# A change to a kernel

A Trainium2 kernel in raw Bass. Each change is traced through the code before it is run; then its result is given, and at the end why.

## The inputs

From the reference program:

~~~python
D_MODEL = 1024
BATCH = 1
SEQ = 256
DEPTH = 1
D_MIX = D_MODEL
ATTN_WIDTH = D_MIX // 2
CONV_WIDTH = D_MIX - ATTN_WIDTH
N_HEADS = 8
HEAD_DIM = ATTN_WIDTH // N_HEADS
CONV_KERNEL = 31
MOBA_BLOCK = 256
MOBA_TOPK = 3
Q_CHUNK = 64
ROPE_THETA = 10000.0
D_FF = -(-8 * D_MODEL // (3 * 256)) * 256
EPS = 1e-6
D_IN = 3 * ATTN_WIDTH + 2 * CONV_WIDTH
DEPTH_2 = 2
CHUNK = 64
Q_BLOCK = 128
N_MIXERS = 2
N_HEADS_2 = 16
HEAD_DIM_2 = 64
D_ATT = N_HEADS_2 * HEAD_DIM_2
SSM_GROUP = 16
D_SSM = D_MODEL
N_GROUPS = D_SSM // SSM_GROUP
STATE = 64
_FF_RAW = -(-8 * D_MODEL // 3)
D_FF_2 = -(-_FF_RAW // 256) * 256
N_FOX = (DEPTH_2 + 1) // 2
N_S5 = DEPTH_2 // 2
DT_MIN = 1e-3
DT_MAX = 1e-1
_drawn_inputs = setup_inputs
def setup_inputs(seed=0):
    out = dict(first_inputs(seed))
    for name, value in second_inputs(seed + 1).items():
        if name != "x":
            out[name + "_2"] = value
    return out
def setup_inputs(seed=0):
    import zlib
    import numpy as np
    out = dict(_drawn_inputs(seed))
    spreads = {}
    factors = {'norm1_g': 3.243,
     'glu_b': 3.31,
     'q_norm_g': 8.0,
     'k_norm_g': 8.0,
     'conv_ln_g': 3.288,
     'conv_ln_b': 3.356,
     'norm2_g': 2.704,
     'fox_q_gain_2': 4.9,
     'fox_k_gain_2': 4.862,
     's5_lam_re_2': 200.0,
     'mix_post_gain_2': 12.055,
     'ffn_pre_gain_2': 7.476,
     'ffn_post_gain_2': 42.208,
     's5_log_dt_2': 54.784,
     's5_lam_im_2': 50.032,
     's5_b_re_2': 64.0,
     's5_b_im_2': 64.0,
     's5_c_re_2': 64.0,
     's5_c_im_2': 64.0}
    for name, (base, spread) in spreads.items():
        noise = np.random.default_rng([zlib.crc32(name.encode()), seed]).standard_normal(out[name].shape)
        drawn = base * np.exp(spread * noise) if base else spread * noise
        out[name] = jnp.asarray(drawn.astype(out[name].dtype))
    for name, factor in factors.items():
        out[name] = (out[name] * factor).astype(out[name].dtype)
    return out
~~~

## The kernel

This version passes the check below. Parts that the changes do not touch are left out, as marked.

~~~python
import math
from contextlib import ExitStack
import numpy as np
import concourse.bass as bass
from concourse import mybir
F32 = mybir.dt.float32
F32R = mybir.dt.float32r
BF16 = mybir.dt.bfloat16
ACT = mybir.ActivationFunctionType
ALU = mybir.AluOpType
AX = mybir.AxisListType
P = 128
TOK = 256
RT = TOK // P
D = 1024
KT = D // P
DFF = 2816
FT = DFF // P
FP = FT // 2
EPS = 1e-6
HD = 64
H1 = 8
H2 = 16
# ... lines 24 to 29 stand in the diff
SC = 16
T = 8
NCH = TOK // T
GB = 4
NBLK = NG // GB
UNIT = 2048
RAW = 4
RING = 2
NEG = -3.0e38
NORMS = ("n1", "q", "k", "ln", "f1", "fp", "blk0", "blk1", "blk2", "blk3", "pm0", "f2", "pf0", "s", "pm1", "f3", "pf1")
NORM_COUNTS = {st: 1 if st in ("q", "k", "ln") or st[:3] == "blk" else RT for st in NORMS}
class Program:
    def __init__(self, nc, ctx, io):
        self.nc, self.ctx, self.io = nc, ctx, io
# ... lines 44 to 46 left out
    KINDS = {
# ... lines 48 to 52 left out
        "head_sums": (("q", "k", "ln", "blk0", "blk1", "blk2", "blk3"), 1),
# ... lines 54 to 60 left out
        "probs": (("a1", "a2"), {"a1": 2 * H1, "a2": 2 * H2}), "max": (("a1", "a2"), {"a1": 2 * H1, "a2": 2 * H2}),
        "scores": (("a1", "a2"), {"a1": H1, "a2": H2}), "turned": (("a1", "a2"), {"a1": H1, "a2": H2}),
        "pt": (("a1", "a2"), {"a1": H1, "a2": H2}), "out": (("a1", "a2"), {"a1": H1, "a2": H2}),
        "heads_in": (("a1", "a2"), {"a1": H1, "a2": H2}), "heads_out": (("a1", "a2"), {"a1": H1, "a2": H2}),
# ... lines 65 to 74 left out
    def sem(self, name):
        shared, _ = self.resolve(name)
        if shared not in self.sems:
            self.sems[shared] = self.ctx.enter_context(self.nc.semaphore(shared))
        return self.sems[shared]
    def past(self, name, value):
        return self.sem(name), self.resolve(name)[1] + value
    def plan_units(self):
# ... lines 83 to 108 left out
        feature_pairs("u", w_in, 3 * AW, 4)
        half_k("q", w_in, 0, 1)
        half_k("k", w_in, AW, 1)
        half_k("v", w_in, 2 * AW, 1)
# ... lines 113 to 115 left out
        for name, c0 in (("fox", D), ("q0", 0), ("v0", 2 * D), ("k1", D + 512), ("q1", 512), ("v1", 2 * D + 512),
# ... lines 117 to 121 left out
        feature_pairs("glu", io["s5_w_glu_2"][0], 0, 4)
        k_pairs("o3", io["s5_w_out_2"][0], 4)
        ffn("f3", io["ffn_w_gate_2"][1], io["ffn_w_up_2"][1], io["ffn_w_down_2"][1])
    def place(self):
# ... lines 126 to 139 left out
        self.actH = fixed("actH", [P, KT, TOK], F32R)
        self.actL = fixed("actL", [P, KT, TOK], F32R)
# ... lines 142 to 145 left out
        self.ident = fixed("ident", [P, P], F32)
        self.ones = fixed("ones", [P, P], F32)
# ... lines 148 to 151 left out
        self.vectors = fixed("vectors", [P, VCOLS + TAPS * 4], F32)
        self.vec, self.taps = self.vectors[:, 0:VCOLS], self.vectors[:, VCOLS:]
# ... lines 154 to 156 left out
        self.ss = fixed("ss", [P, 16], F32)
# ... lines 158 to 163 left out
        self.nmax, self.rsum, self.rinv = (fixed(n, [P, RT, H2], F32) for n in ("nmax", "rsum", "rinv"))
# ... lines 165 to 178 left out
        pen = Pen(P0, W0)
# ... lines 180 to 184 left out
        pen = Pen(W0)
# ... lines 186 to 190 left out
        pen = Pen(W0)
# ... lines 192 to 194 left out
        self.atmp, self.atmp2 = pen("atmp", [P, NG, 4]), pen("atmp2", [P, NG, 4])
        pen = Pen(self.where["postgain0"], self.where["postgain0"] + 8192)
        self.lamdt = pen("s5_lamdt", [P, 3, NG])
        self.small = {n: self.lamdt[:, i] for i, n in enumerate(("LR", "LI", "ldt"))}
        self.small |= {n: pen("s5_" + n, [P, NG]) for n in
                      ("dt lr th k t thr ab sh tt lrc lrb eb r1 r2 den rden em ar ai nre zr zi "
                       "m1").split()}
        pen = Pen(R0, P0)
        self.hpad = pen("hpad", [P, 4, TAPS - 1 + TOK])
        self.cacc = pen("cacc", [P, 4, TOK])
        self.csig = pen("csig", [P, 4, TOK])
        self.qn, self.kn = pen("qn", [P, RT, AW]), pen("kn", [P, RT, AW])
        self.vn = pen("vn", [P, RT, AW])
        self.qt, self.kt1 = pen("qt1", [HD, H1, TOK]), pen("kt1", [HD, H1, TOK])
# ... lines 209 to 215 stand in the diff
        self.rope = at("rope", [P, RT, 2, HD], F32, self.where["pt1"] + 2048)
        self.diag = at("diag", [P, 2 * P], F32, self.where["p1"])
        self.rtmp = at("rtmp", [P, AW], F32, self.where["p1"])
        self.rtmp2 = at("rtmp2", [P, AW], F32, self.where["pt1"])
        pen = Pen(R0, P0)
        self.gH, self.gL = pen("gH", [P, FT, TOK], F32R), pen("gL", [P, FT, TOK], F32R)
        self.sg = pen("sg", [P, 2 * TOK])
        self.prod = pen("prod", [P, 2 * TOK])
        pen = Pen(R0)
        AUG = HD + 2
        self.qa, self.ka = pen("qa", [P, RT, H2, AUG]), pen("ka", [P, RT, H2, AUG])
        self.va = pen("va", [P, RT, D])
        self.ga = pen("ga", [P, RT, D])
        self.qt2, self.kt2 = pen("qt2", [AUG, H2, TOK]), pen("kt2", [AUG, H2, TOK])
# ... lines 230 to 235 left out
        self.fT = at("fT", [H2, TOK], F32, self.where["p2"])
        pen = Pen(R0)
# ... lines 238 to 246 left out
        self.sgT, self.yoT = (at(n, [P, KT, TOK], F32, R0 + 8192 * i) for i, n in enumerate(("sgT", "yoT")))
        self.yoH, self.yoL = (at(n, [P, KT, TOK], F32R, R0 + 8192 * i) for i, n in ((2, "yoH"), (3, "yoL")))
        self.ygT = at("ygT", [P, KT, TOK], F32, self.where["Uall"])
# ... lines 250 to 256 left out
        self.ps = ctx.enter_context(nc.psum_tensor("ps", [P, 8, 512], F32))
# ... lines 258 to 270 left out
    def split_high(self, act, n0, it=0):
# ... lines 272 to 275 left out
        act.activation(self.whi[:, n0 % RING, :], self.wraw[:, n0 % RAW, :], ACT.Copy).then_inc(self.hi_done, 1)
# ... lines 277 to 281 left out
    def mm_features(self, pe, n0, bank, it=0, ready=None, order=range(KT)):
        pe.wait_ge(self.lo_done, n0 + 4 * it + 1)
        s = n0 % RING
        for f in range(2):
            out = self.ps[:, bank, f * TOK:(f + 1) * TOK]
# ... lines 287 to 314 left out
    def mm_k_pair(self, pe, n0, base, xh, xl, k0, kn, waits=(), step=1, first=None):
# ... lines 316 to 319 left out
        for k, r in order:
# ... lines 321 to 323 left out
            h, l = xh[:, k0 + k, r * P:(r + 1) * P], xl[:, k0 + k, r * P:(r + 1) * P]
            w = [[t[:, s, k * 1024 + c * 512:k * 1024 + (c + 1) * 512] for c in range(2)]
                 for t in (self.whi, self.wlo)]
            st, sp_ = k0 + k == 0, k0 + k == kn - 1
# ... lines 328 to 336 left out
    def tp_spot(self, kt, banks):
        b, h = banks[kt % len(banks)], kt // len(banks)
        return self.ps[:, b, h * TOK:(h + 1) * TOK]
    def keep_warm(self, pe, bank, count=WARM):
        for _ in range(count):
            pe.matmul(self.ps[:, bank, :].rearrange("p (a b) -> p a b", a=4), self.identb[:],
                      self.identb[:].unsqueeze(1).to_broadcast([P, 4, P]), start=True, stop=True)
    def pe_turn(self, pe, st, banks, n=KT, scaled=True):
        def one(kt, r):
# ... lines 346 to 349 left out
            return pe.transpose(out, self.nat[:, r, cols], self.ident[:])
# ... lines 351 to 363 left out
    def act_turn(self, act, st, banks, n=KT, gain=None):
        for kt in range(n):
            act.wait_ge(*self.past(st + "_transposed", kt + 1))
            g = 1.0 if gain is None else self.vec[:, gain + kt:gain + kt + 1]
            act.activation(self.actH[:, kt, :], self.tp_spot(kt, banks), ACT.Copy, scale=g)\
               .then_inc(self.sem(st + "_high_ready"), 1)
    def dve_turn(self, dve, st, banks, n=KT, gain=None):
        for kt in range(n):
# ... lines 372 to 375 left out
            else:
                i = dve.scalar_tensor_tensor(self.actL[:, kt, :], self.tp_spot(kt, banks),
                                             self.vec[:, gain + kt:gain + kt + 1], hi, ALU.mult, ALU.subtract)
            i.then_inc(self.sem(st + "_act_ready"), 1)
    def act_squares(self, act, st, src, r, *ready):
        act.wait_ge(*ready)
        act.activation(self.nat[:, r, :], src, ACT.Square, accum_out=self.ss[:, r:r + 1])\
# ... lines 383 to 390 left out
    def pool_rstd(self, pool, st, mean_of, ready, cols=None):
        for i, c in enumerate((slice(0, 1), slice(1, 2)) if cols is None else (slice(0, cols),)):
            rs = self.rs[:, c]
            pool.wait_ge(*self.past(ready, i + 1))
            pool.tensor_scalar(rs, self.ss[:, c], 1.0 / mean_of, EPS, ALU.mult, ALU.add)\
                .then_inc(self.sem(st + "_var"), 1)
            pool.wait_ge(*self.past(st + "_var", i + 1))
            pool.tensor_tensor(rs, rs, self.mhalf[:, c], ALU.pow).then_inc(self.sem(st + "_rstd"), 1)
    def dve_scale(self, dve, st):
        for r in range(RT):
            dve.wait_ge(*self.past(st + "_rstd", r + 1))
            dve.tensor_scalar(self.rdiag[:, r, :], self.ident[:], self.rs[:, r:r + 1], None, ALU.mult)\
# ... lines 403 to 405 left out
    def dve_postnorm(self, dve, st, base, gain, gain_ready, gain_value):
        dve.wait_ge(*self.past(gain_ready, gain_value))
        g = gain[:].rearrange("p (a b) -> p a b", a=2)
        for r in range(RT):
# ... lines 410 to 414 left out
            dve.scalar_tensor_tensor(self.x[:, r, :], self.nat[:, r, :], self.rs[:, r:r + 1], self.x[:, r, :],
                                     ALU.mult, ALU.add).then_inc(self.sem(st + "_x_ready"), 1)
# ... lines 417 to 426 left out
    def act_pair(self, act, st, n0, a, f0, it=0, f_step=0):
# ... lines 428 to 436 left out
        act.activation(dst, self.prod[:].rearrange("p (a b) -> p a b", a=2), ACT.Copy)\
# ... lines 438 to 495 left out
    def pool_prep(self, pool, b0, it=0, step=0):
# ... lines 497 to 504 left out
        def times(out, f, w, n):
            return pool.tensor_tensor(out, f[:, g, :].unsqueeze(3).to_broadcast([P, GB, n, SC]),
                                      w[:, g, :].unsqueeze(2).to_broadcast([P, GB, n, SC]), ALU.mult)
# ... lines 508 to 513 left out
        pool.tensor_tensor(r, r, t[:, :, 0:T, :], ALU.add).then_inc(done, 1)
# ... lines 515 to 518 left out
        pool.tensor_tensor(o, o, t[:], ALU.add).then_inc(done, 1)
    def pe_prep(self, pe, a, b0, it=0, step=0):
# ... lines 521 to 526 left out
        for i in range(GB):
            last = pe.transpose(self.ps[:, a + 2, i * P:(i + 1) * P],
                                self.rtb[:, s, i, :, :].rearrange("p t c -> p (t c)"), self.ident[:])
# ... lines 530 to 535 left out
    def act_prep(self, act, a, b0, it=0, step=0):
# ... lines 537 to 541 left out
        act.activation(self.rsb[:, s], self.ps[:, a + 2, :].rearrange("p (i c) -> p i c", i=GB), ACT.Copy)\
           .then_inc(self.sem("prep_rout"), 1)
        act.wait_ge(*self.past("prep_kmul", b + 1))
        act.activation(self.ksb[:, s, P:2 * P], self.ps[:, a + 3, 0:P], ACT.Copy)\
# ... lines 546 to 554 left out
    def pe_attention(self, pe, st, heads, qt, kt, v, p, pt, sb, tb, o_at, between=None):
# ... lines 556 to 567 left out
        def turn(h):
# ... lines 569 to 571 left out
            for i in range(3):
                last = pe.transpose(self.ps[:, tb[h % 2], i * P:(i + 1) * P], p[:, h % 2, i * P:(i + 1) * P],
                                    self.ident[:])
# ... lines 575 to 596 left out
    def act_attention(self, act, st, h, p, rsum, nmax, sb):
# ... lines 598 to 600 left out
        for r in range(RT):
            c0, nk = (0, P) if r == 0 else (P, 2 * P)
            act.activation(p[:, h % 2, c0:c0 + nk], self.ps[:, sb[h % 2], c0:c0 + nk], ACT.Exp,
                           bias=nmax[:, r, h:h + 1], accum_out=rsum[:, r, h:h + 1])\
               .then_inc(self.sem(st + "_probs"), 1)
    def dve_attention(self, dve, st, heads, pt, nmax, sb, tb, between=None):
        h0, h1 = heads
        for h in range(h0, h1 + 1):
            if h < h1:
                dve.wait_ge(*self.past(st + "_scores", h + 1))
                for r in range(RT):
                    c0, nk = (0, P) if r == 0 else (P, 2 * P)
                    dve.reduce_max(nmax[:, r, h:h + 1], self.ps[:, sb[h % 2], c0:c0 + nk], AX.X, negate=True)\
                       .then_inc(self.sem(st + "_max"), 1)
            if h > h0:
                g = h - 1
                dve.wait_ge(*self.past(st + "_turned", g + 1))
                if g >= 2:
                    dve.wait_ge(*self.past(st + "_out", g - 1))
                dve.tensor_copy(pt[:, g % 2, :], self.ps[:, tb[g % 2], 0:384]).then_inc(self.sem(st + "_pt"), 1)
            if between:
                between(h)
    def pe_heads(self, pe, st, src, heads, ready, value, banks, first_fill):
        pe.wait_ge(*self.past(ready, value))
        w = src.shape[-1]
        for f in range((heads[1] - heads[0]) // 2):
# ... lines 627 to 629 left out
            for i in range(2):
                for r in range(RT):
                    c = (2 * i + r) * P
                    last = pe.transpose(self.ps[0:w, banks[n % 2], c:c + P], src[:, r, heads[0] + 2 * f + i, :],
                                        self.ident[:])
            last.then_inc(self.sem(st + "_heads_in"), 1)
    def act_heads(self, act, st, dst, heads, banks, first_fill):
        w = dst.shape[0]
        for f in range((heads[1] - heads[0]) // 2):
# ... lines 639 to 641 left out
            act.activation(dst[:, h:h + 2, :], self.ps[0:w, banks[n % 2], :].rearrange("p (h t) -> p h t", h=2),
                           ACT.Copy).then_inc(self.sem(st + "_heads_out"), 1)
class Chain:
    def __init__(self, eng, sem):
        self.eng, self.sem, self.n = eng, sem, 0
# ... lines 647 to 650 left out
    def wait(self, n=None):
# ... lines 652 to 655 left out
def pool_constants(m, pool):
    c = Chain(pool, m.sem("pool_chain"))
    for t, v in ((m.ident, 0.0), (m.ones, 1.0), (m.tri, 1.0), (m.swap, 0.0), (m.identb, 0.0), (m.maskb, 0.0),
                 (m.mhalf, -0.5), (m.halfpi, math.pi / 2), (m.hpad[:, :, 0:TAPS - 1], 0.0)):
# ... lines 660 to 664 left out
    select(m.ident[:], ALU.not_equal, 1.0, 0, -1, 1)
# ... lines 666 to 673 left out
def cmul(c, pool, out, x, y, tmp):
# ... lines 675 to 682 left out
    c.step(pool.tensor_tensor(oi, oi, t2, ALU.add))
    c.wait()
def powers(c, pool, tr, ti, base, tmp1, tmp2, count):
# ... lines 686 to 691 left out
    while n < count - 1:
        k = min(n, count - 1 - n)
        b = [t[:, :, n:n + 1].to_broadcast([P, NG, k]) for t in (tr, ti)]
# ... lines 695 to 703 left out
def pool_s5_scalars(m, c, pool):
# ... lines 705 to 713 left out
    c(ts(s["k"], s["th"], 1.0 / TWO_PI, ROUND, ALU.mult, ALU.add))
    c(ts(s["k"], s["k"], ROUND, None, ALU.subtract))
    for i, part in enumerate((PI_A, PI_B, PI_C)):
        c(ts(s["t"], s["k"], part, None, ALU.mult))
# ... lines 718 to 722 left out
    tt(s["den"], s["den"], s["m1"], ALU.add).then_inc(m.sem("den"), 1)
def pool_s5_growth(m, c, pool):
# ... lines 725 to 735 left out
    c(tt(s["em"], s["em"], s["eb"], ALU.add))
    c.step(ts(m.magT[:], s["em"], 1.0, None, ALU.add))
# ... lines 738 to 745 left out
    for out, (a, b), (d, e), op in (("zr", ("nre", "LR"), ("ai", "LI"), ALU.add),
# ... lines 747 to 751 left out
def pool_s5_inputs(m, c, pool):
    s = m.small
    pool.wait_ge(*m.past("b_in", 16))
    z = [s[n][:].unsqueeze(2).to_broadcast([P, NG, SC]) for n in ("zr", "zi")]
    re, im = m.Bri[:, 0], m.Bri[:, 1]
    for out, a, b, op in ((m.BB1, re, im, ALU.subtract), (m.BB2, im, re, ALU.add)):
# ... lines 758 to 760 left out
def pool_s5_powers(m, c, pool):
    powers(c, pool, m.AR, m.AI, (m.small["ar"][:], m.small["ai"][:]), m.atmp, m.atmp2, T + 1)
    pool.memset(m.zero1[:], 0.0).then_inc(m.sem("powers"), 1)
def s5_power_tables(m):
    up, dn = slice(0, 64), slice(64, 128)
    rev = slice(T - 1, None, -1)
    parts = []
    for out, top, sign_t, bottom, sign_b, ks in (
            (m.F1, m.AR, 1.0, m.AI, -1.0, slice(0, T + 1)), (m.F2, m.AI, -1.0, m.AR, -1.0, slice(0, T + 1)),
            (m.G1, m.AR, 1.0, m.AI, 1.0, rev), (m.G2, m.AI, -1.0, m.AR, 1.0, rev)):
        parts += [(out[up, :, :], top[up, :, ks], sign_t), (out[dn, :, :], bottom[dn, :, ks], sign_b)]
    return parts
def pool_s5_phases(m, c, pool):
# ... lines 774 to 787 left out
    powers(c, pool, m.CT, m.ST, (cr, ci), m.ctmp1, m.ctmp2, NCH)
    c(pool.tensor_scalar(m.ST[64:128, :, :], m.ST[64:128, :, :], -1.0, None, ALU.mult))
    c.step(pool.memset(m.D0[:, :, 0:1], 0.0))
    c.step(pool.tensor_copy(m.D0[:, :, 1:NCH], mg.unsqueeze(2).to_broadcast([P, NG, NCH - 1])))
    c.wait()
    pool.memset(m.zero1[:], 0.0).then_inc(m.sem("phases"), 1)
N1, N2, MIXPRE, FFNPRE, GLUB, DWB, LNG, LNB, SKIP = 0, 8, 16, 32, 48, 56, 60, 64, 68
# ... lines 795 to 797 left out
def build(nc, io, out):
    with ExitStack() as ctx:
        m = Program(nc, ctx, io)
        sem, ps, first = m.sem, m.ps, m.first
        nmax, rsum, rinv = m.nmax, m.rsum, m.rinv
# ... lines 803 to 840 left out
        def _(pool):
            c = pool_constants(m, pool)
            m.pool_rstd(pool, "n1", D, "n1_squares")
            pool.wait_ge(*m.past("qk_in", 16 * 2))
            for i in (0, 2):
                c(pool.tensor_scalar(m.qkg[:, i, :], m.qkg[:, i, :], HD ** -0.5, None, ALU.mult))
            for i in range(2):
                for r in range(RT):
                    g = m.qkg[:, i, :]
                    c.step(pool.tensor_tensor(m.ropeg[:, i, r, 0, :], m.rope[:, r, 0, :], g, ALU.mult))
                    for h in range(2):
                        a, b = slice(32 * h, 32 * h + 32), slice(32 - 32 * h, 64 - 32 * h)
                        last = pool.tensor_tensor(m.ropeg[:, i, r, 1, a], m.rope[:, r, 1, a], m.qkg[:, i, b],
                                                  ALU.mult)
                        if (i, r, h) == (1, RT - 1, 1):
                            last.then_inc(sem("rope_ready"), 1)
# ... lines 857 to 889 stand in the diff
            with pool.Fori(0, (FP - 1) // 2) as it:
                for j in range(2):
                    m.pool_prep(pool, 1 + j, it, 2)
            for b in range(FP, NBLK):
                m.pool_prep(pool, b)
            m.pool_rstd(pool, "fp", D, "fp_squares")
            for r in range(RT):
                c.step(pool.memset(m.qa[:, r, :, HD:HD + 1], 1.0))
                c.step(pool.memset(m.ka[:, r, :, HD + 1:HD + 2], 1.0))
            for i, (t, g) in enumerate(((m.ka, 3), (m.qa, 2), (m.ka, 3), (m.qa, 2))):
                m.pool_rstd(pool, f"blk{i}", HD, f"blk{i}_head_sums", 16)
                for r in range(RT):
                    pool.wait_ge(*m.past("head_normed", 2 * i + r + 1))
                    v = t[:, r, 8 * (i // 2):8 * (i // 2) + 8, 0:HD]
                    pool.tensor_tensor(v, v, m.qkg[:, g:g + 1, :].to_broadcast([P, 8, HD]), ALU.mult)\
                        .then_inc(sem("gained"), 1)
            m.pool_rstd(pool, "pm0", D, "pm0_squares")
            m.pool_rstd(pool, "f2", D, "f2_squares")
            pool_s5_phases(m, c, pool)
            m.pool_rstd(pool, "pf0", D, "pf0_squares")
            m.pool_rstd(pool, "s", D, "s_squares")
# ... lines 911 to 918 left out
            m.pool_rstd(pool, "pm1", D, "pm1_squares")
            m.pool_rstd(pool, "f3", D, "f3_squares")
            m.pool_rstd(pool, "pf1", D, "pf1_squares")
        @block.tensor
        def _(pe):
            idn = m.ident
            pe.wait_ge(*m.past("consts", 1))
            m.keep_warm(pe, 7, 8)
            m.pe_turn(pe, "n1", (4, 5, 6, 7, 2, 3))
            for i in range(4):
                m.mm_features(pe, first["u"] + i, i, ready="n1_act_ready" if i == 0 else None)
            for name, banks in (("q", (4, 5)), ("k", (6, 7)), ("v", (0, 1))):
                if name == "v":
                    pe.wait_ge(*m.past("glu", 4))
                for h in range(2):
                    m.mm_half_k(pe, first[name] + h, banks, h)
            m.pe_heads(pe, "a1", m.qn[:].rearrange("p r (h d) -> p r h d", d=HD), (0, H1), "q_ready", 2, (2, 3), 0)
            m.keep_warm(pe, 4, 16)
            m.pe_heads(pe, "a1", m.kn[:].rearrange("p r (h d) -> p r h d", d=HD), (0, H1), "k_ready", 2, (2, 3),
# ... lines 938 to 970 stand in the diff
            pe.wait_ge(*m.past("ln_diag", 2))
            pe.matmul(ps[:, 3, 0:TOK], m.ones[:], m.diag[:], start=True, stop=True).then_inc(sem("ln_spread"), 1)
            m.mm_k_pair(pe, n + 1, 4, m.actH, m.actL, 2, KT, (("ao_act_ready", 3),))
            m.mm_k_pair(pe, n + 2, 4, m.actH, m.actL, 4, KT, (("conv_low", 1),))
            m.mm_k_pair(pe, n + 3, 4, m.actH, m.actL, 6, KT, (("conv_low", 3),), first="o1_first")
            m.keep_warm(pe, 3, 8)
            m.pe_turn(pe, "f1", (0, 1, 2, 3, 6, 7))
            m.pe_ffn(pe, "f1", 4, prep=True)
            m.keep_warm(pe, 4)
            m.pe_turn(pe, "fp", (0, 1, 2, 3, 4, 5))
            n = first["fox"]
            m.mm_half_k(pe, n, (6, 7), 0, "fp_act_ready")
            pe.wait_ge(*m.past("wf_split", 1))
            for k in range(KT):
                pe.wait_ge(*m.past("fp_act_ready", k + 1))
                o = ps[0:H2, 3, 0:TOK]
# ... lines 987 to 998 left out
            for i, banks in ((1, (4, 5)), (2, (6, 7))):
# ... lines 1000 to 1003 left out
                if i == 1:
# ... lines 1005 to 1007 left out
                    pe.matmul(ps[:, 1, H2:2 * H2], m.ones[:], lf[:, 0, :], start=True, stop=False)
# ... lines 1009 to 1038 left out
            m.keep_warm(pe, 2, 12)
# ... lines 1040 to 1043 left out
            m.keep_warm(pe, 3)
            m.pe_turn(pe, "f2", (0, 1, 2, 3, 6, 7))
            m.pe_ffn(pe, "f2", 4)
            m.keep_warm(pe, 7)
# ... lines 1048 to 1082 left out
            def swap(j, src, bank, ready, value, done):
                pe.wait_ge(*m.past(ready, value))
                pe.matmul(ps[:, bank, :], m.swap[:],
                          src[:, 16 * j:16 * j + 16, :].rearrange("p g c -> p (g c)"), start=True, stop=True)\
# ... lines 1087 to 1092 left out
            m.keep_warm(pe, 7, 12)
# ... lines 1094 to 1111 left out
            for i in range(4):
                m.mm_features(pe, first["glu"] + i, i, ready="yg_act_ready" if i == 0 else None,
# ... lines 1114 to 1117 left out
            m.keep_warm(pe, 3)
# ... lines 1119 to 1121 left out
        def _(act):
# ... lines 1123 to 1128 left out
            act.wait_ge(*m.past("vectors_in", 16))
            m.act_turn(act, "n1", (4, 5, 6, 7, 2, 3), gain=N1)
            m.split_high(act, 1)
            act.dma_start(m.qkg[:].rearrange("p a d -> p (a d)"), io["head_gains"].to_broadcast([P, 4 * HD]))\
# ... lines 1133 to 1141 left out
            for j in range(4):
                act.wait_ge(m.used, first["u"] + 3 + j // 2)
                act.activation(m.csig[:, j, :], ps[:, 2 + j // 2, (j % 2) * TOK:(j % 2 + 1) * TOK], ACT.Sigmoid,
                               bias=m.vec[:, GLUB + 4 + j:GLUB + 5 + j]).then_inc(sem("sig"), 1)
            m.split_high(act, 5)
            m.split_high(act, 6)
            m.split_high(act, 7)
            def head_squares(st, banks, unit, sq):
                act.wait_ge(m.used, unit)
                for r in range(RT):
                    act.activation(sq[:, r, :], ps[:, banks[r], :], ACT.Square).then_inc(sem(st + "_sq"), 1)
            act.wait_ge(*m.past("glu", 4))
            head_squares("q", (4, 5), first["q"] + 2, m.sq1)
            f5 = sem("s5_functions")
            act.wait_ge(*m.past("angle", 1))
            act.activation(m.sinT[:], s5["thr"], ACT.Sin).then_inc(f5, 1)
            act.activation(s5["sh"], s5["thr"], ACT.Sin, scale=0.5).then_inc(f5, 1)
            act.wait_ge(*m.past("abs_angle", 1))
            act.activation(m.cosT[:], s5["ab"], ACT.Sin, scale=-1.0, bias=m.halfpi[:]).then_inc(f5, 1)
            act.activation(s5["tt"], s5["lrc"], ACT.Tanh, scale=0.5).then_inc(f5, 1)
# ... lines 1162 to 1171 stand in the diff
            m.split_high(act, 9)
            act.wait_ge(*m.past("q_head_sums", 1))
            head_squares("k", (6, 7), first["k"] + 2, m.sq1)
            m.split_high(act, 10)
            m.split_high(act, 11)
            m.act_heads(act, "a1", m.qt, (0, H1), (2, 3), 0)
            for r in range(RT):
                act.wait_ge(m.used, first["v"] + 2)
                act.activation(m.vn[:, r, :], ps[:, r, :], ACT.Copy).then_inc(sem("v_out"), 1)
            m.act_heads(act, "a1", m.kt1, (0, H1), (2, 3), H1 // 2)
# ... lines 1182 to 1197 stand in the diff
            def cv_high(j):
                act.wait_ge(*m.past("cv_silu", j + 1))
                act.activation(m.actH[:, 4 + j, :], m.csq[:, j, :], ACT.Copy).then_inc(sem("cv_high"), 1)
            for j in range(4):
                act.activation(m.csq[:, j, :], m.cacc[:, j, :], ACT.Silu, scale=m.vec[:, LNG + j:LNG + j + 1],
                               bias=m.vec[:, LNB + j:LNB + j + 1]).then_inc(sem("cv_silu"), 1)
                if j > 0:
                    cv_high(j - 1)
            cv_high(3)
            m.split_high(act, 13)
            m.split_high(act, 14)
            for r in range(RT):
                m.act_squares(act, "f1", m.x[:, r, :], r, *m.past("f1_x_ready", r + 1))
            m.act_turn(act, "f1", (0, 1, 2, 3, 6, 7), gain=N2)
# ... lines 1212 to 1219 left out
            act.dma_start(m.fb[:], io["fox_b_f_2"].to_broadcast([P, H2])).then_inc(sem("fb_in"), 16)
            act.dma_start(m.gb[0][:], io["mix_post_gain_2"][0:1, :].to_broadcast([P, D])).then_inc(sem("gain0_in"), 16)
            act.dma_start(m.gb[1][:], io["ffn_post_gain_2"][0:1, :].to_broadcast([P, D])).then_inc(sem("gain1_in"), 16)
            m.act_turn(act, "fp", (0, 1, 2, 3, 4, 5), gain=MIXPRE)
            act.wait_ge(*m.past("wf_in", 16))
            act.activation(m.wfH[:], m.wf[:], ACT.Copy).then_inc(sem("wf_high"), 1)
# ... lines 1226 to 1228 left out
            act.activation(m.fl[:, 2], m.fl[:, 1], ACT.Exp, scale=-1.0).then_inc(sem("f_exp"), 1)
# ... lines 1230 to 1232 left out
            def block_out(i, banks):
                act.wait_ge(m.used, n + 2 * i + 2)
                half = i // 3 if i < 6 else i - 6
                for r in range(RT):
                    b = ps[:, banks[r], :]
                    if i < 6 and i % 3 < 2:
                        t = (m.ka, m.qa)[i % 3]
                        act.activation(t[:, r, 8 * half:8 * half + 8, 0:HD], b.rearrange("p (h d) -> p h d", d=HD),
                                       ACT.Copy).then_inc(sem("fox_out"), 1)
                    else:
                        f, dst = (ACT.Copy, m.va) if i < 6 else (ACT.Sigmoid, m.ga)
                        act.activation(dst[:, r, 512 * half:512 * half + 512], b, f).then_inc(sem("fox_out"), 1)
            def block_squares(i):
                if i < 6 and i % 3 < 2:
# ... lines 1247 to 1250 left out
                    for r in range(RT):
                        act.wait_ge(*m.past("fox_out", 2 * i + r + 1))
                        act.activation(m.sq2[:, r, :].rearrange("p (h d) -> p h d", d=HD),
                                       t[:, r, 8 * half:8 * half + 8, 0:HD], ACT.Square)\
# ... lines 1255 to 1263 left out
            for h in range(16):
                m.act_attention(act, "a2", h, m.p2, rsum, nmax, (0, 1))
# ... lines 1266 to 1278 left out
            act.dma_start(m.gb[0][:], io["mix_post_gain_2"][1:2, :].to_broadcast([P, D])).then_inc(sem("gain0_in"), 16)
# ... lines 1280 to 1287 left out
            act.dma_start(m.gb[1][:], io["ffn_post_gain_2"][1:2, :].to_broadcast([P, D])).then_inc(sem("gain1_in"), 16)
            m.act_turn(act, "s", (4, 5, 6, 7, 2, 3), gain=MIXPRE + 8)
            def yo_high(i):
                act.wait_ge(*m.past("gated", i + 1))
                act.activation(m.yoH[:, 2 * i:2 * i + 2, :], m.yoT[:, 2 * i:2 * i + 2, :], ACT.Copy)\
                   .then_inc(sem("yo_high"), 1)
            m.split_high(act, n + 1)
            for i in range(4):
                if i % 2 == 0:
                    act.wait_ge(m.used, n + i + 1)
                    act.activation(m.uT[:, :, :, i, :], ps[:, i, :].rearrange("p (h c t) -> p h t c", h=2, t=T),
                                   ACT.Copy).then_inc(sem("ut_a"), 1)
                if i < 3:
                    m.split_high(act, n + 2 + i)
            for h in range(2):
                act.wait_ge(*m.past("u_chunked", 2 * h + 1))
                act.activation(m.Ur[:, 8 * h:8 * h + 8, 0:4, :].rearrange("p q t c -> p t q c"),
                               ps[:, 4 + 2 * h, :].rearrange("p (t q c) -> p t q c", t=4, q=8), ACT.Copy)\
                   .then_inc(sem("ur_a"), 1)
            for b in range(2):
                act.wait_ge(*m.past("u_turned", b + 1))
                act.activation(m.Uall[:, 4 * b:4 * b + 4, :, :],
                               ps[:, b, :].rearrange("p (q j c) -> p q j c", q=4, j=4), ACT.Copy)\
                   .then_inc(sem("u_out_a"), 1)
            for b in (0, 2):
                act.wait_ge(*m.past("v_done", b + 1))
                act.activation(m.Vc[:, 4 * b:4 * b + 4, :], ps[:, 4 + b, :].rearrange("p (q s) -> p q s", q=4),
                               ACT.Copy).then_inc(sem("vc_a"), 1)
            for b in (0, 2):
                act.wait_ge(*m.past("v_turned", b + 1))
                act.activation(m.V[:].rearrange("p (j q) c -> p q j c", j=4)[:, 4 * b:4 * b + 4],
                               ps[:, b, :].rearrange("p (q j c) -> p q j c", q=4, j=4), ACT.Copy)\
                   .then_inc(sem("vo_a"), 1)
            m.split_high(act, n + 5)
            for b in (0, 2):
                act.wait_ge(*m.past("y_done", b + 1))
                act.activation(m.Ysb[:, :, 4 * b:4 * b + 4, :].rearrange("p t q c -> p q t c"),
                               ps[:, b, :].rearrange("p (q t c) -> p q t c", q=4, t=T), ACT.Copy)\
                   .then_inc(sem("y_out_a"), 1)
            for i, kt in enumerate(Y_ORDER + (None,)):
# ... lines 1328 to 1330 left out
                if i > 0:
                    act.wait_ge(*m.past("gelu", i))
                    act.activation(m.actH[:, Y_ORDER[i - 1], :], m.ygT[:, Y_ORDER[i - 1], :], ACT.Copy)\
                       .then_inc(sem("yg_high_ready"), 1)
            n = first["glu"]
# ... lines 1336 to 1352 left out
        def _(dve):
            c = Chain(dve, sem("dve_chain"))
# ... lines 1355 to 1357 left out
            dve.wait_ge(*m.past("vectors_in", 16))
# ... lines 1359 to 1361 left out
            for j in range(4):
                dve.wait_ge(*m.past("sig", j + 1))
                dve.scalar_tensor_tensor(m.hpad[:, j, TAPS - 1:], ps[:, j // 2, (j % 2) * TOK:(j % 2 + 1) * TOK],
                                         m.vec[:, GLUB + j:GLUB + j + 1], m.csig[:, j, :], ALU.add, ALU.mult)\
                   .then_inc(sem("glu"), 1)
# ... lines 1367 to 1370 left out
            taps_left = [(k, j) for k in range(TAPS) for j in range(2)]
            steps = {}
            def conv(count):
                for _ in range(min(count, len(taps_left))):
                    k, j = taps_left.pop(0)
                    w = m.taps[:, 4 * k + j:4 * k + j + 1]
                    src = m.hpad[:, j, k:k + TOK]
                    if k == 0:
                        if j == 0:
                            dve.wait_ge(*m.past("glu", 4))
                        i = dve.tensor_scalar(m.cacc[:, j, :], src, w, m.vec[:, DWB + j:DWB + j + 1], ALU.mult, ALU.add)
                    else:
                        c.wait(steps[j])
                        i = dve.scalar_tensor_tensor(m.cacc[:, j, :], src, w, m.cacc[:, j, :], ALU.mult, ALU.add)
                    steps[j] = c.step(i)
            def s5_reciprocals():
                dve.wait_ge(*m.past("s5_functions", 4))
                c(dve.tensor_scalar(s5["r2"], s5["tt"], -1.0, 1.0, ALU.mult, ALU.add))
# ... lines 1389 to 1391 left out
            def head_norms(st, banks, t, ki, unit):
                dve.wait_ge(*m.past(st + "_sq", 2))
                dve.reduce_sum(m.ss[:], m.sq1[:].rearrange("p r (h d) -> p (r h) d", d=HD), AX.X)\
                   .then_inc(sem(st + "_head_sums"), 1)
                if st == "q":
                    conv(4)
                    m.split_low(dve, unit)
                else:
                    s5_reciprocals()
                    conv(6)
# ... lines 1402 to 1404 left out
                for r in range(RT):
                    rs = m.rs[:, 8 * r:8 * r + 8].unsqueeze(2).to_broadcast([P, 8, HD])
                    c(dve.tensor_tensor(hd(m.rtmp[:]), hd(ps[:, banks[r], :]), rs, ALU.mult))
                    tb = [m.ropeg[:, ki, r, i:i + 1, :].to_broadcast([P, 8, HD]) for i in range(2)]
                    c.step(dve.tensor_tensor(hd(t[:, r, :]), hd(m.rtmp[:]), tb[0], ALU.mult))
                    halves = m.rtmp[:].rearrange("p (h a d) -> p h a d", a=2, d=32)
                    for a in range(2):
                        s_ = m.ropeg[:, ki, r, 1:2, 32 * a:32 * a + 32].to_broadcast([P, 8, 32])
                        c.step(dve.tensor_tensor(hd(m.rtmp2[:])[:, :, 32 * a:32 * a + 32], halves[:, :, 1 - a, :], s_,
                                                 ALU.mult))
                    c.wait()
                    dve.tensor_tensor(t[:, r, :], t[:, r, :], m.rtmp2[:], ALU.add).then_inc(sem(st + "_ready"), 1)
                    if st == "q" and r == 0:
                        m.split_low(dve, unit + 1)
                    dve.wait_ge(*m.past(st + "_ready", r + 1))
            conv(6)
            m.split_low(dve, 6)
            conv(4)
            m.split_low(dve, 7)
            head_norms("q", (4, 5), m.qn, 0, 8)
# ... lines 1425 to 1446 stand in the diff
                dve.tensor_tensor(m.nat[:, r, 0:AW].rearrange("p (h d) -> p h d", d=HD),
# ... lines 1448 to 1461 stand in the diff
            m.split_low(dve, 12)
            for j in range(4):
                dve.wait_ge(*m.past("cv_high", j + 1))
                dve.tensor_tensor(m.actL[:, 4 + j, :], m.csq[:, j, :], m.actH[:, 4 + j, :].bitcast(F32),
                                  ALU.subtract).then_inc(sem("conv_low"), 1)
            m.split_low(dve, 13)
            m.split_low(dve, 14)
            def residual(st, base, first, used):
                for r in range(RT):
                    dve.wait_ge(*(m.past(first, 1) if r == 0 else (m.used, used)))
                    xr = m.x[:, r, :].rearrange("p (a b) -> p a b", a=2)
                    dve.tensor_tensor(xr, xr, m.acc_row(base, r), ALU.add).then_inc(sem(st + "_x_ready"), 1)
            residual("f1", 4, "o1_first", m.first["o1"] + 4)
# ... lines 1475 to 1486 left out
            dve.tensor_copy(m.fT[:], ps[0:H2, 3, 0:TOK]).then_inc(sem("f_out"), 1)
# ... lines 1488 to 1490 left out
            c(dve.tensor_tensor(m.fl[:, 0], ps[:, 0, 0:2 * H2].rearrange("p (r h) -> p r h", r=2),
                                m.fb[:].unsqueeze(1).to_broadcast([P, RT, H2]), ALU.add))
# ... lines 1493 to 1497 left out
            def head_sums(blk):
                st = f"blk{blk}"
                dve.wait_ge(*m.past(st + "_sq", 2))
                dve.reduce_sum(m.ss[:], m.sq2[:].rearrange("p r (h d) -> p (r h) d", d=HD), AX.X)\
                   .then_inc(sem(st + "_head_sums"), 1)
            def head_norm(blk):
                dve.wait_ge(*m.past(f"blk{blk}_rstd", 1))
                t, h0 = (m.ka, m.qa)[blk % 2], 8 * (blk // 2)
                for r in range(RT):
                    v = t[:, r, h0:h0 + 8, 0:HD]
                    dve.tensor_tensor(v, v, m.rs[:, 8 * r:8 * r + 8].unsqueeze(2).to_broadcast([P, 8, HD]),
# ... lines 1509 to 1540 left out
            def half_out(half, banks, done):
# ... lines 1542 to 1544 left out
                for r in range(RT):
                    dve.tensor_tensor(m.nat[:, r, 64 * h0:64 * h0 + 512].rearrange("p (h d) -> p h d", d=HD),
                                      ps[:, banks[r], :].rearrange("p (h d) -> p h d", d=HD),
                                      rinv[:, r, h0:h0 + 8].unsqueeze(2).to_broadcast([P, 8, HD]), ALU.mult)\
                       .then_inc(sem(done), 1)
            second = False
            m.dve_attention(dve, "a2", (0, 8), m.pt2, nmax, (0, 1), (2, 3), others)
            half_out(0, (4, 5), "half_out")
            second = True
            m.dve_attention(dve, "a2", (8, 16), m.pt2, nmax, (0, 1), (2, 3), others)
# ... lines 1555 to 1604 left out
            for j in range(4):
# ... lines 1606 to 1609 left out
                c(dve.tensor_tensor(m.V[:, grp[j], :], m.V[:, grp[j], :], m.W[:, grp[j], :], ALU.add))
                dve.tensor_tensor_scan(flat(m.W[:, grp[j], :]), flat(m.D0[:, grp[j], :]), flat(m.V[:, grp[j], :]), 0.0,
                                       ALU.mult, ALU.add).then_inc(sem("scanned"), 1)
# ... lines 1613 to 1630 left out
            for i, kt in enumerate(Y_ORDER):
                j, h = divmod(kt, 2)
                dve.wait_ge(*m.past("y_turned", h + 1))
                yT = ps[:, 4 + 2 * h:6 + 2 * h, :].rearrange("p b (t j c) -> p (b t) j c", t=4, j=4)
                dve.scalar_tensor_tensor(m.ygT[:, kt, :].rearrange("p (c t) -> p t c", t=T), m.uT[:, h, :, j, :],
                                         m.vec[:, SKIP + kt:SKIP + kt + 1], yT[:, :, j, :], ALU.mult, ALU.add)\
# ... lines 1637 to 1646 left out
            n = first["glu"]
# ... lines 1648 to 1667 left out
def rope_table():
    pos = np.arange(TOK, dtype=np.float32)
# ... lines 1670 to 1674 left out
def lay_out(inputs):
# ... lines 1676 to 1678 left out
    vec = [pieces(a[n]) for n in ("norm1_g", "norm2_g", "mix_pre_gain_2", "ffn_pre_gain_2", "glu_b", "dw_b",
                                  "conv_ln_g", "conv_ln_b", "s5_d_2")]
    vec.append(np.zeros((P, VCOLS - SKIP - KT), np.float32))
    taps = a["dw_w"][0].reshape(TAPS, 4, P).transpose(2, 0, 1).reshape(P, TAPS * 4)
    arrays = {name: a[name] for name in BIG}
    arrays["vectors"] = np.concatenate(vec + [taps], 1)
# ... lines 1685 to 1692 left out
def kernel(**inputs):
# ... lines 1694 to 1699 left out
    out = nc.dram_tensor("out", (1, TOK, D), F32, kind="ExternalOutput").ap()
# ... lines 1701 to 1703 left out
~~~

## The check

Each version is built for the chip and then run in the instruction-level simulator with its race detector on. The run must end, and the outputs must be finite and agree with the reference within bounds. A version can fail by a data race, a semaphore race, a deadlock, NaN or inf, wrong values, a read of memory that it has not written, or a refusal by the build. The simulator fills memory that was never written with NaN and refuses most reads of bytes that still belong to an earlier tile.

## Change 1, to the kernel above

~~~diff
--- before.py
+++ after.py
@@ -24,6 +24,7 @@
 AW = H1 * HD
 TAPS = 31
 TAPG = 8
+PE_TAPS = 2 * TAPS
 WARM = 17
 VCOLS = 80
 NG = 64
@@ -209,7 +210,6 @@
         self.p1 = pen("p1", [P, 2, 384])
         self.pt1 = pen("pt1", [P, 2, 384])
         self.ropeg = pen("ropeg", [P, 2, RT, 2, HD])
-        self.ctmp = pen("ctmp", [P, TOK])
         self.dtaps = at("dtaps", [P, 2 * TAPG, P], F32, self.where["nat"])
         self.sq1 = at("sq1", [P, RT, AW], F32, self.where["csig"])
         self.csq = at("csq", [P, 4, TOK], F32, self.where["csig"])
@@ -857,33 +857,15 @@
                         else:
                             c.step(last)
             pool_s5_scalars(m, c, pool)
-            pool.wait_ge(*m.past("vectors_in", 16))
-            pool.wait_ge(*m.past("glu", 3))
-            def conv(k0, k1):
-                acc = m.cacc[:, 2, :]
-                for k in range(k0, k1):
-                    w = m.taps[:, 4 * k + 2:4 * k + 3].to_broadcast([P, TOK])
-                    src, out = m.hpad[:, 2, k:k + TOK], acc if k == 0 else m.ctmp[:]
-                    c(pool.tensor_tensor(out, src, w, ALU.mult))
-                    if k == 0:
-                        c(pool.tensor_tensor(acc, acc, m.vec[:, DWB + 2:DWB + 3].to_broadcast([P, TOK]), ALU.add))
-                    elif k < TAPS - 1:
-                        c(pool.tensor_tensor(acc, acc, m.ctmp[:], ALU.add))
-                    else:
-                        pool.tensor_tensor(acc, acc, m.ctmp[:], ALU.add).then_inc(sem("conv_pool"), 1)
-            conv(0, 5)
             m.pool_rstd(pool, "q", HD, "q_head_sums", 16)
-            conv(5, 7)
             m.pool_rstd(pool, "k", HD, "k_head_sums", 16)
-            conv(7, TAPS)
             pool_s5_growth(m, c, pool)
-            m.pool_rstd(pool, "ln", AW, "ln_head_sums", 2)
             pool_s5_powers(m, c, pool)
             pool_s5_inputs(m, c, pool)
+            m.pool_rstd(pool, "ln", AW, "ln_head_sums", 2)
             m.pool_rstd(pool, "f1", D, "f1_squares")
             pool.wait_ge(*m.past("c_in", 16))
-            pool.wait_ge(*m.past("tables_a", 4))
-            pool.wait_ge(*m.past("tables_d", 4))
+            pool.wait_ge(*m.past("tables_a", 8))
             for b in range(2):
                 pool.memset(m.ksb[:, b, 0:P], 0.0).then_inc(sem(f"prep_stored{b}"), 1)
             m.pool_prep(pool, 0)
@@ -938,33 +920,28 @@
                        H1 // 2)
             pe.wait_ge(*m.past("a1_heads_out", H1))
             pe.wait_ge(*m.past("v_out", 2))
-            def conv_and_norm(i):
-                h, part = divmod(i, 3)
-                if h < 4:
-                    for k in range(TAPG * h + 3 * part, min(TAPG * h + 3 * part + 3, TAPG * h + TAPG, TAPS)):
-                        if k % TAPG == 0:
-                            pe.wait_ge(*m.past("dtaps_ready", h + 1))
-                        last = pe.matmul(ps[:, 2, 0:TOK], m.dtaps[:, k % (2 * TAPG), :], m.hpad[:, 3, k:k + TOK],
-                                         start=(k == 0), stop=(k == TAPS - 1))
-                    if part == 2:
-                        last.then_inc(sem("conv_tensor"), 1)
-                elif (h, part) == (6, 0):
-                    pe.wait_ge(*m.past("conv_done", 1))
-                    pe.wait_ge(*m.past("conv_pool", 1))
-                    for j in range(4):
-                        last = pe.matmul(ps[:, 3, 0:TOK], m.ones[:], m.cacc[:, j, :], start=(j == 0), stop=(j == 3))
-                    last.then_inc(sem("ln_sum"), 1)
-                elif (h, part) == (7, 0):
-                    pe.wait_ge(*m.past("ln_sq", 1))
-                    for r in range(RT):
-                        for j in range(4):
-                            last = pe.matmul(ps[:, 3, r:r + 1], m.csq[:, j, r * P:(r + 1) * P], m.ones[:, 0:1],
-                                             start=(j == 0), stop=(j == 3))
-                    last.then_inc(sem("ln_second"), 1)
+            def conv(i):
+                for f in range(3 * i, min(3 * i + 3, PE_TAPS)):
+                    part, k = divmod(f, TAPS)
+                    if f % TAPG == 0:
+                        pe.wait_ge(*m.past("dtaps_ready", f // TAPG + 1))
+                    tap = pe.matmul(ps[:, 2 + part, 0:TOK], m.dtaps[:, f % (2 * TAPG), :],
+                                    m.hpad[:, 3 - part, k:k + TOK], start=(k == 0), stop=(k == TAPS - 1))
+                    if f % TAPG == TAPG - 1 or f == PE_TAPS - 1:
+                        tap.then_inc(sem("conv_tensor"), 1)
             m.pe_attention(pe, "a1", (0, H1), m.qt, m.kt1, m.vn, m.p1, m.pt1, (4, 5), (6, 7),
-                           lambda r, h: ps[:, r, h * HD:(h + 1) * HD], conv_and_norm)
-            m.keep_warm(pe, 6, 7)
+                           lambda r, h: ps[:, r, h * HD:(h + 1) * HD], conv)
+            pe.wait_ge(*m.past("conv_done", 2))
+            for j in range(4):
+                last = pe.matmul(ps[:, 3, 0:TOK], m.ones[:], m.cacc[:, j, :], start=(j == 0), stop=(j == 3))
+            last.then_inc(sem("ln_sum"), 1)
             m.pe_turn(pe, "ao", (0, 1, 2), n=4, scaled=False)
+            pe.wait_ge(*m.past("ln_sq", 1))
+            for r in range(RT):
+                for j in range(4):
+                    last = pe.matmul(ps[:, 3, r:r + 1], m.csq[:, j, r * P:(r + 1) * P], m.ones[:, 0:1],
+                                     start=(j == 0), stop=(j == 3))
+            last.then_inc(sem("ln_second"), 1)
             n = first["o1"]
             ao = (("ao_act_ready", 1),)
             m.mm_k_pair(pe, n, 4, m.actH, m.actL, 0, KT, ao)
@@ -1162,10 +1139,10 @@
             act.activation(s5["eb"], s5["lrb"], ACT.Exp).then_inc(f5, 1)
             m.split_high(act, 8)
             def tap_diagonals(g):
-                ks = range(TAPG * g, min(TAPG * g + TAPG, TAPS))
-                for k in ks:
-                    i = act.activation(m.dtaps[:, k % (2 * TAPG), :], m.ident[:], ACT.Copy,
-                                       scale=m.taps[:, 4 * k + 3:4 * k + 4])
+                for f in range(TAPG * g, min(TAPG * g + TAPG, PE_TAPS)):
+                    part, k = divmod(f, TAPS)
+                    i = act.activation(m.dtaps[:, f % (2 * TAPG), :], m.ident[:], ACT.Copy,
+                                       scale=m.taps[:, 4 * k + 3 - part:4 * k + 4 - part])
                 i.then_inc(sem("dtaps_ready"), 1)
             act.wait_ge(*m.past("n1_transposed", KT))
             tap_diagonals(0)
@@ -1182,16 +1159,16 @@
             tap_diagonals(1)
             for h in range(H1):
                 m.act_attention(act, "a1", h, m.p1, rsum, nmax, (4, 5))
-                if h < 2:
+                if h < 6:
                     act.wait_ge(*m.past("conv_tensor", h + 1))
                     tap_diagonals(2 + h)
-                if h == 5:
-                    act.wait_ge(*m.past("ln_centred", 1))
-                    act.activation(m.csq[:], m.cacc[:], ACT.Square).then_inc(sem("ln_sq"), 1)
+                else:
+                    act.wait_ge(*m.past("powers", 1))
+                    for out, src, sign in s5_power_tables(m)[4 * (h - 6):4 * (h - 5)]:
+                        act.activation(out, src, ACT.Copy, scale=sign).then_inc(sem("tables_a"), 1)
             m.act_turn(act, "ao", (0, 1, 2), n=4)
-            act.wait_ge(*m.past("powers", 1))
-            for out, src, sign in s5_power_tables(m)[:4]:
-                act.activation(out, src, ACT.Copy, scale=sign).then_inc(sem("tables_a"), 1)
+            act.wait_ge(*m.past("ln_centred", 1))
+            act.activation(m.csq[:], m.cacc[:], ACT.Square).then_inc(sem("ln_sq"), 1)
             m.split_high(act, 12)
             act.wait_ge(*m.past("ln_second", 1))
             act.wait_ge(*m.past("ln_normed", 1))
@@ -1425,22 +1402,16 @@
             head_norms("k", (6, 7), m.kn, 1, 10)
             m.split_low(dve, 10)
             m.split_low(dve, 11)
-            def conv_and_norm(h):
-                if h < 5:
-                    conv(12)
-                if h == 4:
-                    dve.wait_ge(*m.past("conv_tensor", 4))
+            def conv_part(h):
+                if h < 7:
+                    conv(6)
+                if h in (4, 7):
+                    j = 3 if h == 4 else 2
+                    dve.wait_ge(*m.past("conv_tensor", 4 if h == 4 else 8))
                     c.wait()
-                    dve.tensor_scalar(m.cacc[:, 3, :], ps[:, 2, 0:TOK], m.vec[:, DWB + 3:DWB + 4], None, ALU.add)\
-                       .then_inc(sem("conv_done"), 1)
-                if h == 5:
-                    dve.wait_ge(*m.past("ln_sum", 1))
-                    dve.scalar_tensor_tensor(m.cacc[:], ps[:, 3:4, 0:TOK].to_broadcast([P, 4, TOK]), -1.0 / AW,
-                                             m.cacc[:], ALU.mult, ALU.add).then_inc(sem("ln_centred"), 1)
-                if h == 7:
-                    dve.wait_ge(*m.past("ln_second", 1))
-                    dve.tensor_copy(m.ss[:, 0:2], ps[:, 3, 0:2]).then_inc(sem("ln_head_sums"), 1)
-            m.dve_attention(dve, "a1", (0, H1), m.pt1, nmax, (4, 5), (6, 7), conv_and_norm)
+                    dve.tensor_scalar(m.cacc[:, j, :], ps[:, 5 - j, 0:TOK],
+                                      m.vec[:, DWB + j:DWB + j + 1], None, ALU.add).then_inc(sem("conv_done"), 1)
+            m.dve_attention(dve, "a1", (0, H1), m.pt1, nmax, (4, 5), (6, 7), conv_part)
             dve.wait_ge(*m.past("a1_out", H1))
             c(dve.reciprocal(rinv[:, :, 0:H1], rsum[:, :, 0:H1]))
             for r in range(RT):
@@ -1448,14 +1419,16 @@
                                   ps[:, r, :].rearrange("p (h d) -> p h d", d=HD),
                                   rinv[:, r, 0:H1].unsqueeze(2).to_broadcast([P, H1, HD]), ALU.mult)\
                    .then_inc(sem("ao_nat_ready"), 1)
+            dve.wait_ge(*m.past("ln_sum", 1))
+            dve.scalar_tensor_tensor(m.cacc[:], ps[:, 3:4, 0:TOK].to_broadcast([P, 4, TOK]), -1.0 / AW,
+                                     m.cacc[:], ALU.mult, ALU.add).then_inc(sem("ln_centred"), 1)
             m.dve_turn(dve, "ao", (0, 1, 2), n=4)
+            dve.wait_ge(*m.past("ln_second", 1))
+            dve.tensor_copy(m.ss[:, 0:2], ps[:, 3, 0:2]).then_inc(sem("ln_head_sums"), 1)
             dve.wait_ge(*m.past("ln_rstd", 1))
             for r in range(RT):
                 dve.tensor_scalar(m.diag[:, r * P:(r + 1) * P], m.ident[:], m.rs[:, r:r + 1], None, ALU.mult)\
                    .then_inc(sem("ln_diag"), 1)
-            dve.wait_ge(*m.past("powers", 1))
-            for out, src, sign in s5_power_tables(m)[4:]:
-                dve.tensor_scalar(out, src, sign, None, ALU.mult).then_inc(sem("tables_d"), 1)
             dve.wait_ge(*m.past("ln_spread", 1))
             dve.tensor_tensor(m.cacc[:], m.cacc[:], ps[:, 3:4, 0:TOK].to_broadcast([P, 4, TOK]), ALU.mult)\
                .then_inc(sem("ln_normed"), 1)
~~~

### Trace

1. Hunks in order.
 - Constants: `PE_TAPS = 62`.
 - Placement: `ctmp`, the last tile of its pen, is dropped.
 - Pool: the tap work for part 2 goes, with its waits on `vectors_in` and `glu` 3 and its `conv_pool` increment. `pool_s5_powers` and `pool_s5_inputs` move ahead of the `ln` rstd. The table wait becomes `tables_a` 8.
 - PE: taps of parts 3 and 2 go to banks 2 and 3 through the `dtaps` ring. The layer-norm sums move after attention.
 - ACT: `tap_diagonals` covers eight groups. All eight table parts are written in heads 6 and 7. The square into `csq` moves after `act_turn`.
 - DVE: `conv(6)` for seven steps, `conv_done` twice, centring after the `nat` writes, and the table writes removed.

2. Do the flat indices cover every tap? For f=0..30, `divmod(f, TAPS)` gives part 0, plane 3, bank 2. For f=31..61 it gives part 1, plane 2, bank 3. The diagonal scale is column `4*k+3-part`: 3 at f=0, 2 at f=31 and 122 at f=61. PE uses `hpad[:, 3 - part, k:k+TOK]`, so planes and taps agree. The last taps are issued at i=20. The old code did work at (7, 0), which is i=21, so i=20 is reached; at i=21 the range is empty.

3. Semaphore counts. `conv_tensor` rises at f=7, 15, 23, 31, 39, 47, 55 and 61, eight times. Groups 0 and 1 are built before attention, and `2 + h` for h=0..5 gives groups 2..7, so `dtaps_ready` also ends at 8. Group 7 has six taps, f=56..61, in slots 8..13. PE waits at f%8==0 for `f // TAPG + 1`, which is 1 at f=0 and 8 at f=56.

4. Is a ring slot overwritten too early? Group 2+h replaces group h. ACT first waits `conv_tensor` h+1, raised by the last matmul of group h. At h=0 that is f=7, and at h=5 it is f=47. The Trainium skill's TensorE page states that matmuls start and complete in program order, so that increment covers the whole group.

5. Does the ring deadlock? The body of `pe_attention` is left out, but the old `divmod(i, 3)` indicates three calls per head. f=16 falls in i=5 and needs group 2, hence ACT head 0 and f=7 at i=2. f=32 falls in i=10, needing ACT head 2 and f=23 at i=7. f=56 falls in i=18, step 6, needing ACT head 5 and f=47 at i=15. DVE at h=4 waits for f=31 at i=10 in step 3. DVE at h=7 waits for f=61 at i=20 in step 6, after it has issued its max of head 7. Each need points to an earlier step.

6. Does DVE finish planes 0 and 1? `taps_left` has 31*2=62 entries. The calls before attention are 6, 4, 4 and 6, or 20. Then h=0..6 gives 42, for 62 exactly. At h=7, `c.wait()` stands before the plane 2 write and its `conv_done`.

7. PSUM banks 2 and 3. Before attention PE waits `a1_heads_out` H1, so both are drained. At h=4 DVE reads bank 2 after `conv_tensor` 4; f=31 is already in bank 3 and f=30 is complete. Later taps write bank 3 only, so PE and DVE do not share a bank. DVE reads bank 3 at h=7 after all 62 taps. The `ln_sum` matmuls into bank 3 follow `conv_done` 2, which also frees bank 2 for `pe_turn`. Each group begins with `start=(k == 0)` in its own bank, so neither clears the other's bits.

8. Is `cacc` complete for the sum? Planes 0 and 1 are covered by the chain wait at h=7, plane 3 by the first `conv_done`, and plane 2 by the second. PE demands 2. The lost `conv_pool` wait is replaced because DVE now writes plane 2. `hpad` plane 2 is readable: PE waited `glu` 4 before the v product and `consts` before everything.

9. `dtaps` lies on `nat`, 16*128*4 = 8192 bytes. DVE writes `nat[:, r, 0:AW]` after attention, having passed `conv_tensor` 8. Every diagonal has been read by then, and ACT's writes precede those reads through `dtaps_ready`.

10. The tail, followed for a cycle. PE: `conv_done` 2, `ln_sum`, `ao` turns, wait `ln_sq`. DVE: `a1_out`, `ao_nat_ready`, wait `ln_sum`, `ln_centred`, `dve_turn`, wait `ln_second`. ACT: `act_turn`, wait `ln_centred`, `ln_sq`. The nat writes precede the wait on `ln_sum`, and PE's sum precedes the turns, so none waits on a successor. PE's `ln_second` write to bank 3 follows DVE's centring read through `ln_centred` and `ln_sq`. `ln_spread` follows the DVE copy to `ss` through `ln_diag` 2.

11. Weight ring in the tail: ACT issues `split_high(act, 12)` after `ln_sq`. The first o1 product on PE comes after `ln_second`, which needs only `ln_sq`. That product needs `ao_act_ready` from `dve_turn`, placed before DVE's wait on `ln_second`. No cycle appears.

12. Tables: h=6 takes `[0:4]` and h=7 takes `[4:8]`, eight increments, matching Pool's wait. Parts 4..7 read through `rev` with step -1 on ACT instead of DVE. The operand form is a start plus signed steps, and input and output both start at partition 0 or 64, so they stay legal. `Copy` with a float scale is already used for parts 0..3. `tables_d` has no remaining printed user.

13. Does ACT's wait on `powers` at h=6 close a loop? Pool now runs q and k rstd, growth and powers with no wait on the layer norm in the printed lines. The old position behind `ln_head_sums` would have been circular, since that now follows attention; the move removes it. Shared rstd counts still rise in the order q, k, ln, f1.

14. Pool's removed `glu` 3 wait: `q_head_sums` follows `q_sq`, issued by ACT after `glu` 4, so later Pool work is still behind it. `vectors_in` has no later printed Pool reader of `vec`.

15. Earlier writes: powers and tables now run during attention. The attention tiles are in `Pen(R0, P0)`, while `atmp` follows a `Pen(W0)`. Exact homes of `AR` and `F1`..`G2` are left out. The issue point of the `b_in` load is left out too; Pool now waits on it before `ln_rstd`. No printed line makes either a fault.

16. Forecast: no failure follows from the printed lines. The riskiest access is the `nat` write over `dtaps`, closed by DVE's wait on `conv_tensor` 8. Remaining doubt is a hang through `b_in` or an alias of the table memory. The version is expected to pass.

Verdict before the run: it passes the check (chance of passing: 82 in 100).

### Result

The version passed the check. It also gave the right result on a Trainium2 chip.

## Why change 1 passed

A near version failed with a data race:

~~~text
PsumBankConflict: PSUM bank conflict (core 0): DVE READ(ps) and the earlier PE WRITE(ps) both use PSUM bank 2, partitions 0-31, and nothing orders them: the earlier instruction is PE instruction #506 and engine DVE is only synchronized with PE instructions through #485.
Prior Instruction I-1610 :  PE Matmult out=[dt.float32@ps_set+1280:[[4096, 128], [1, 256]]] in=[dt.float32@hpad_120_set+590:[[1144, 128], [1, 256]], dt.float32@dtaps_131_set+128:[[2048, 128], [1, 128]]] start_tensor_calc=False stop_tensor_calc=False tile_size=(128, 128) tile_position=(0, 0) 
[cut]
~~~

From that version to this one:

~~~diff
--- before.py
+++ after.py
@@ -926,5 +926,5 @@
                     if f % TAPG == 0:
                         pe.wait_ge(*m.past("dtaps_ready", f // TAPG + 1))
-                    tap = pe.matmul(ps[:, 2, part * TOK:(part + 1) * TOK], m.dtaps[:, f % (2 * TAPG), :],
+                    tap = pe.matmul(ps[:, 2 + part, 0:TOK], m.dtaps[:, f % (2 * TAPG), :],
                                     m.hpad[:, 3 - part, k:k + TOK], start=(k == 0), stop=(k == TAPS - 1))
                     if f % TAPG == TAPG - 1 or f == PE_TAPS - 1:
@@ -1410,5 +1410,5 @@
                     dve.wait_ge(*m.past("conv_tensor", 4 if h == 4 else 8))
                     c.wait()
-                    dve.tensor_scalar(m.cacc[:, j, :], ps[:, 2, (3 - j) * TOK:(4 - j) * TOK],
+                    dve.tensor_scalar(m.cacc[:, j, :], ps[:, 5 - j, 0:TOK],
                                       m.vec[:, DWB + j:DWB + j + 1], None, ALU.add).then_inc(sem("conv_done"), 1)
             m.dve_attention(dve, "a1", (0, H1), m.pt1, nmax, (4, 5), (6, 7), conv_part)
~~~

The easiest place to break is DVE's read of the plane 3 result at head 4, while PE is already on plane 2's taps. `conv_tensor` 4 is raised at f=31, so that wait says nothing about later taps.

Here `ps[:, 2 + part, 0:TOK]` puts f=0..30 in bank 2 and f=31..61 in bank 3. `ps[:, 5 - j, 0:TOK]` reads bank 2 for j=3 and bank 3 for j=2, the latter only after `conv_tensor` 8. No tap write is still open on the bank being read.

The near version put both parts in bank 2, in different column halves. Its PE write at offset 1280 is 2\*512+256, bank 2's second half. `hpad` offset 590 is 2\*286+18, so k=18 and f=49, and `dtaps` slot 49%16=1 agrees. The DVE read is likely the j=3 read at head 4. The message names neither instruction's source line, but the j=2 read waits for the last tap.

The deciding rule is in the message and the Trainium skill's PSUM page: two engines whose accesses nothing orders must be kept apart by bank or 32-partition quadrant, and disjoint columns do not help. The page reports collisions on chip with wrong reads. This version's chip run gave the right result; the near version on a chip is not run.

The trace in hindsight. The forecast was right. Step 7 decided it: after `conv_tensor` 4 "Later taps write bank 3 only", and bank 3 is read after all 62 taps. The near run confirms that this separation matters. The recounted numbers hold: eight `conv_tensor` increments, 20+42=62 DVE taps, f=56 at i=18, f=47 at i=15.

Step 5 inferred three calls per head from the old `divmod(i, 3)`, because the body of `pe_attention` is left out. Step 15 left the `b_in` issue point and the homes of `AR` and `F1`..`G2` open. The passing run settles both doubts for this check: no hang and no harmful alias was reported.

To carry over. When a second accumulation is added on PE beside one that another engine drains midway, check that its writes go to a different PSUM bank or 32-partition quadrant from the drain or are ordered against it, since disjoint columns of one bank and quadrant still conflict when nothing orders them. Check also which matmul the drain's semaphore value covers.
